# A change to a kernel

A Trainium2 kernel in raw Bass. Each change is traced through the code before it is run; then its result is given, and at the end why.

## The inputs

From the reference program:

~~~python
D_MODEL = 1024
BATCH = 1
SEQ = 256
DEPTH = 1
N_MEM = 256
D_FF = 2816
NORM_EPS = 1e-6
NEG_INF = -1e30
FORCE_SCORE = 1e4
NSA_HEADS = 8
NSA_GROUPS = 2
NSA_HPG = NSA_HEADS // NSA_GROUPS
NSA_HEAD_DIM = 64
CMP_BLOCK = 32
CMP_STRIDE = 16
CMP_HIDDEN = 256
SEL_BLOCK = 64
SEL_TOPK = 16
WINDOW = 512
WIN_QBLOCK = 128
SEL_QCHUNK = 16
REL_BUCKETS = 32
REL_MAX_DIST = 128
DN_HEADS = 4
DN_HEAD_DIM = 128
DN_CONV = 4
DN_CHUNK = 64
X_HEADS = 4
X_HEAD_DIM = 128
N_BRANCH = 3
NSA_Q = NSA_HEADS * NSA_HEAD_DIM
NSA_KV = NSA_GROUPS * NSA_HEAD_DIM
DN_W = DN_HEADS * DN_HEAD_DIM
X_W = X_HEADS * X_HEAD_DIM
IN_SPLITS = (NSA_Q, 6 * NSA_KV, 3 * NSA_HEADS, 3 * DN_W, DN_HEADS, DN_HEADS, DN_W, X_W)
IN_WIDTH = NSA_Q + 6 * NSA_KV + 3 * NSA_HEADS + 3 * DN_W + 2 * DN_HEADS + DN_W + X_W
DEPTH_2 = 2
D_CONV = D_MODEL // 2
D_POOL = D_MODEL // 2
CONV_K = 31
POOL_WINDOWS = (2, 4, 8, 16)
N_POOL_GROUPS = len(POOL_WINDOWS)
POOL_GROUP = D_POOL // N_POOL_GROUPS
N_BRANCHES = 2
def setup_inputs(seed=0):
    out = dict(first_inputs(seed))
    for name, value in second_inputs(seed + 1).items():
        if name != "x":
            out[name + "_2"] = value
    return out
def setup_inputs(seed=0):
    import zlib
    import numpy as np
    out = dict(_drawn_inputs(seed))
    spreads = {}
    factors = {'ffn1_pre_norm': 2.872,
     'ffn1_post_norm': 4.124,
     'cmp_pos_k': 8.0,
     'dn_out_norm': 3.703,
     'mem_norm': 8.0,
     'mix_post_norm': 4.019,
     'ffn2_pre_norm': 4.852,
     'ffn2_post_norm': 6.469,
     'mixer_norm_g_2': 5.493,
     'b_ada_2': 3.068,
     'conv_b_2': 8.0,
     'conv_ln_g_2': 8.0,
     'conv_ln_b_2': 8.0,
     'b_conv_out_2': 8.0,
     'pool_scale_2': 3.626,
     'ffn_norm_g_2': 3.329,
     'b_router_group_2': 8.0,
     'b_router_expert_2': 8.0}
    for name, (base, spread) in spreads.items():
        noise = np.random.default_rng([zlib.crc32(name.encode()), seed]).standard_normal(out[name].shape)
        drawn = base * np.exp(spread * noise) if base else spread * noise
        out[name] = jnp.asarray(drawn.astype(out[name].dtype))
    for name, factor in factors.items():
        out[name] = (out[name] * factor).astype(out[name].dtype)
    return out
~~~

## The kernel

This version passes the check below. Parts that the changes do not touch are left out, as marked.

~~~python
from contextlib import ExitStack
import numpy as np
import concourse.bass as bass
from concourse import mybir
from concourse.alu_op_type import AluOpType as ALU
F32 = mybir.dt.float32
F32R = mybir.dt.float32r
BF16 = mybir.dt.bfloat16
ACT = mybir.ActivationFunctionType
X_AXIS = mybir.AxisListType.X
P = 128
T = 256
QT = T // P
D = 1024
DC = D // P
# ... lines 16 to 19 left out
RAW = 6
# ... lines 21 to 24 left out
HEADS, GROUPS, HPG, DH = 8, 2, 4, 64
# ... lines 26 to 29 left out
BROW = 384
# ... lines 31 to 33 left out
EXPERTS, EGROUPS, EPG, EH = 32, 4, 8, 256
PAIRS = EXPERTS // 2
# ... lines 36 to 64 left out
GU_D = [("gu", 0), ("gu", 1), ("gu", 2), ("gu", 3), ("d", 0), ("gu", 4), ("d", 1), ("gu", 5), ("gu", 6), ("d", 2),
        ("gu", 7), ("d", 3)]
def moe_order():
    out = [("gu", 0, k) for k in range(8)]
    for p in range(1, PAIRS):
        out += [(what, p if what == "gu" else p - 1, k) for what, k in GU_D]
    return out + [("d", PAIRS - 1, k) for k in range(4)]
MOE_ORDER = {t: n for n, t in enumerate(moe_order())}
def moe_place(what, p, k):
# ... lines 74 to 157 stand in the diff
    out += [("dn", m, True) for m in range(8)] + [("z", m, True) for m in range(4)]
    out += [("dv", m, True) for m in range(4)] + [("kv", m, True) for m in range(4)]
    out += [("v", m, True) for m in range(2)] + [("q", m, True) for m in range(4)]
    out += [("memq", m, True) for m in range(4)]
# ... lines 162 to 166 left out
    for l in range(LAYERS):
        out += [(f"a{l}", m, True) for m in range(8)] + [(f"p{l}", m, True) for m in range(4)]
        out += [(f"G{l}", m, False) for m in range(16)]
# ... lines 170 to 173 left out
STREAM = stream()
# ... lines 175 to 179 left out
SIDE, RING = RAW + 2, RAW + 2 + 2 * AHEAD
# ... lines 181 to 184 left out
def ring(l):
    first = START[f"moe{l}"] - 6 * EXPERTS * l
    out = [(first + j) % RAW for j in range(RAW)] + list(range(RAW, SIDE))
# ... lines 188 to 206 left out
PEELED = {"ffn1": 2, "ffn2": 1}
FIRST_F = {"ffn1": 0, "ffn2": FC}
TILES_OF = {"ffn1": 3 * FC, "ffn2": 3 * FC}
def moe_tile(l, what, p, k):
    return START[f"moe{l}"] + moe_place(what, p, k)
def along(value, i, per):
    return value if i is None else value + per * i
def swiglu_steps(eng, stage, step):
# ... lines 215 to 217 left out
    first = 2 + 12 * PEELED[stage]
# ... lines 219 to 248 left out
ADA_AT = {"ffn1": 0, "ffn2": ADA_TILES}
# ... lines 250 to 349 left out
def assign_banks():
    last, open_bank, transposing = [0], [None], [True]
    def event(what, n, part=None):
        if what == "token":
            TOKEN_BANK[n] = 1 - (last[0] if open_bank[0] is None else open_bank[0])
            last[0] = TOKEN_BANK[n]
        elif what == "out_low":
            transposing[0] = False
        elif what == "stream":
            stage, m, _ = STREAM[n]
            if part[0] == 0:
                if stage == "gate" and transposing[0]:
                    FILL_BANK[n] = 1
                elif stage == "w1":
                    FILL_BANK[n] = m // 4
                elif (stage, m) == ("v", 1):
                    FILL_BANK[n] = FILL_BANK[n - 1]
                else:
                    FILL_BANK[n] = 1 - last[0]
                last[0] = FILL_BANK[n]
            open_bank[0] = FILL_BANK[n] if not part[2] or (stage, m) == ("v", 0) else None
    mixer_events(event)
assign_banks()
def program(nc, wstream, ada_d, c_d, consts_d, params_d, x_d, mem_d, rows_d, out_d):
    with ExitStack() as ctx:
        sems = {}
        def s(name):
            name = SHARED.get(name, (name, 0))[0]
            if name not in sems:
                sems[name] = ctx.enter_context(nc.semaphore(name))
            return sems[name]
# ... lines 381 to 413 left out
        work = [ctx.enter_context(nc.psum_tensor(f"work{i}", [P, 512], F32)) for i in range(4)]
# ... lines 415 to 421 left out
        def spread(ap, shape, steps):
            return bass.AP(tensor=ap.tensor, offset=ap.offset, ap=[list(ap.ap[0])] + [[st, n] for st, n in zip(steps, shape)])
# ... lines 424 to 470 left out
        select = sb("select", [P, QT, PAIRS, P], F32R)
        selectT = sb("selectT", [P, PAIRS, T], F32R)
# ... lines 473 to 482 left out
        yshi = sb("yshi", [P, D], F32R)
        yslo = sb("yslo", [P, D], F32R)
        rt = sb("rt", [P, 640])
        halves = sb("halves", [P, QT, PAIRS, 4], F32R)
        identr = sb("identr", [P, P], F32R)
        turned = pair_a[:, 1, :].rearrange("p (f s) -> p f s", f=2)
        overflow = sb("overflow", [1, LAYERS], mybir.dt.int32)
        def tile_loaded(eng, r, i=None, turn=6):
            name = f"loaded{SLOT[r]}"
            eng.wait_ge(s(name), along(after(name, 16 * USES[r]), i, 16 * (turn // (RING if of_experts(r) else RAW))))
        EVAC = {}
        for r, (stage, what, _) in enumerate(STREAM):
            if stage.rstrip("01") in ("memk", "dn", "z", "dv", "q", "kv", "memq", "gate", "a", "p", "G") or (
                    (stage, what) in (("memv", 2), ("memv", 3), ("v", 1))):
# ... lines 497 to 505 stand in the diff
                    gu = [moe_place("gu", p, k) for k in range(8)]
                    d = [moe_place("d", p, k) for k in range(4)]
                    unit(2 * p + j, gu, d, i)
            pair(0, None)
            with eng.Fori(0, PAIRS - 2) as i:
                pair(1, i)
            pair(PAIRS - 1, None)
        block = ctx.enter_context(nc.Block())
        @block.sync
        def _(sp):
# ... lines 516 to 519 left out
            def load(r, i=None):
                q = BEFORE[r]
                l = int(STREAM[r][0][-1]) if of_experts(r) else None
                if l is not None and SLOT[r] >= RAW and (q is None or q < START[f"moe{l}"]):
                    if SLOT[r] >= SIDE:
                        sp.wait_ge(s("pe_tile"), SPLITS[last_split(l, (SLOT[r] - SIDE) % AHEAD)] + 1)
                    else:
                        sp.wait_ge(s("pe_tile"), START[f"pool{l}"] + 1)
                elif q in NUMBER:
                    sp.wait_ge(s("lo_done"), along(NUMBER[q] + 1, i, 6))
                elif q is not None:
                    sp.wait_ge(s("pe_tile"), along(q + 1, i, RING))
                turn = RING if l is not None else RAW
                src = wstream[r] if i is None else wstream[bass.ds(r + turn * i, 1)].rearrange("o p c -> (o p) c")
                sp.dma_start(tiles[SLOT[r]][:], src).then_inc(s(f"loaded{SLOT[r]}"), 16)
            def load_ada(a, i=None):
                if a >= ADA_RING:
                    sp.wait_ge(s("ada_done"), along(a - ADA_RING + 1, i, ADA_RING))
                src = ada_d[a] if i is None else ada_d[bass.ds(a + ADA_RING * i, 1)].rearrange("o p c -> (o p) c")
# ... lines 539 to 547 left out
            while r < len(STREAM):
                stage = STREAM[r][0]
                if stage in TILES_OF and r == START[stage] + RAW:
                    turns = (TILES_OF[stage] - RAW) // 6
                    first = ADA_AT.get(stage)
                    if first is not None:
                        if stage == "ffn2":
                            sp.wait_ge(s("pe_tile"), START["wout"])
# ... lines 556 to 584 left out
        def _(pool):
            pool.wait_ge(s("pe_tile"), 2)
            pool.dma_start(mem_in[:, :], mem_d.rearrange("p c t -> p (c t)")).then_inc(s("mem_loaded"), 16)
            pool.wait_ge(s("pe_tile"), 10)
# ... lines 589 to 597 left out
            for l in range(LAYERS):
                pool.wait_ge(s("flag_ready"), l + 1)
                with pool.If(pool.value_load(overflow[0:1, l:l + 1], min_val=0, max_val=1) > 0):
                    def unit(u, gu, d, i):
                        if u > 0:
                            pool.wait_ge(s(f"spare_free{l}"), along(u, i, 2))
                        half = slice(512 * (u % 2), 512 * (u % 2) + 512)
# ... lines 605 to 616 left out
        def _(pe):
# ... lines 618 to 649 left out
            def hold(bank, n):
                if bank in reader:
                    pe.wait_ge(s(reader[bank][0]), after(*reader[bank]))
                for _ in range(n):
                    pe.matmul(work[bank][:, :], zero[:, :], spread(zero[:, 0:1], (512,), (0,)), start=True, stop=True)
# ... lines 655 to 665 left out
            def tile_ready(r, i=None, turn=6):
                if r in NUMBER:
                    pe.wait_ge(s("lo_done"), along(NUMBER[r] + 1, i, turn))
                    return whi[NUMBER[r] % AHEAD], wlo[NUMBER[r] % AHEAD]
                tile_loaded(pe, r, i, turn)
                return tiles[SLOT[r]], None
# ... lines 672 to 689 left out
                        mm.then_inc(s("pe_tile"), 1)
# ... lines 691 to 699 left out
                            mm.then_inc(s("pe_tile"), 1)
# ... lines 701 to 707 left out
                    mm.then_inc(s("pe_tile"), 1)
# ... lines 709 to 713 left out
                mm.then_inc(s("pe_tile"), 1)
# ... lines 715 to 724 left out
                mm.then_inc(s("pe_tile"), 1)
            def stream_part(r, a, b, last):
                stage, m, _ = STREAM[r]
# ... lines 728 to 738 left out
                if stage == "w1":
                    w = tiles[SLOT[r]]
                    for k in range(a // 2, b // 2):
                        jj, half = k // 2, k % 2
# ... lines 743 to 761 left out
                    mm.then_inc(s("pe_tile"), 1)
# ... lines 763 to 768 left out
                mm.then_inc(s("pe_tile"), 1)
            def out_tiles(stage, ready, count, k, hold_last, hold_after):
                for n in range(DC):
                    r = START[stage] + n
                    half, m2 = n // 4, n % 4
# ... lines 774 to 782 left out
                    mm.then_inc(s("pe_tile"), 1)
# ... lines 784 to 792 left out
            def swiglu(stage, out_reader, out_count):
                claim(["acc"], out_reader, out_count)
                clear([acc[:, b * 512:(b + 1) * 512] for b in range(4)])
                base = FIRST_F[stage]
# ... lines 797 to 825 left out
                    mm.then_inc(s("pe_tile"), 1)
# ... lines 827 to 1112 left out
            for l in range(LAYERS):
# ... lines 1114 to 1124 left out
                for m in range(16):
                    feature_tile(START[f"G{l}"] + m, hhi, hlo, m % 4)
# ... lines 1127 to 1136 left out
                h, lo = tile_ready(START[f"pool{l}"])
                for m in range(DC):
                    a = slice(m * P, (m + 1) * P)
                    mm = product(acc_c[:, m, :], [((h[:, a], lo[:, a]), (phi[:, m // 2, :], plo[:, m // 2, :]))])
                mm.then_inc(s("pe_tile"), 1)
# ... lines 1142 to 1154 left out
                mm.then_inc(s("router_mm"), 1)
                claim(["acc"], "ht_low", 4 * (l + 1))
                for b in range(QT * DC):
# ... lines 1158 to 1163 stand in the diff
                pe.matmul(work[1][:, 0:32], upper, m0, start=True, stop=True)
                pe.matmul(work[1][:, 32:64], ones, m0, start=True, stop=False)
                pe.matmul(work[1][:, 32:64], upper, m1, start=False, stop=True)
# ... lines 1167 to 1171 left out
                claim(range(4), "y_low", 2 * PAIRS * (l + 1))
                with pe.If(pe.value_load(overflow[0:1, l:l + 1], min_val=0, max_val=1) > 0):
                    def unit(u, gu, d, i):
# ... lines 1175 to 1193 left out
                pe.wait_ge(s("slots_ready"), 4 * l + 1)
                base = PAIRS * l
                tok_hi = hhi[:, :, :].rearrange("p c t -> p (c t)")
                tok_lo = hlo[:, :, :].rearrange("p c t -> p (c t)")
                def gather(bank, c, sel):
                    for j, tok in enumerate((tok_hi, tok_lo)):
                        for q in range(QT):
# ... lines 1201 to 1253 stand in the diff
                                           w[:, e * 512:(e + 1) * 512], start=(k == 0), stop=(k == DC - 1),
# ... lines 1255 to 1276 stand in the diff
                            mm = pe.matmul(work[2 + half][own, :], turned[:, f, own], w[:, e * 512:(e + 1) * 512],
                                           start=(f == 0), stop=(f == 1), skip_group_check=True)
# ... lines 1279 to 1296 stand in the diff
        def _(act):
            done = [0, 0]
            def hi(n, i=None, turn=6):
                if n >= len(SPLITS):
                    return
                tile_loaded(act, SPLITS[n], i, turn)
                if n in SPLIT_AFTER:
                    act.wait_ge(s("pe_tile"), SPLIT_AFTER[n] + 1)
                elif n >= AHEAD:
                    act.wait_ge(s("pe_tile"), along(SPLITS[n - AHEAD] + 1, i, turn))
                act.activation(whi[n % AHEAD][:], tiles[SLOT[SPLITS[n]]][:], ACT.Copy).then_inc(s("hi_done"), 1)
            def evac(r, out, bank, func=ACT.Copy):
                act.wait_ge(s("pe_tile"), r + 1)
# ... lines 1310 to 1315 left out
            def square(j, src):
                a = slice(j * 512, (j + 1) * 512)
# ... lines 1318 to 1322 left out
            def squares_ffn(n, end):
                for j in range(4):
                    if j < 3:
                        act.wait_ge(s("ffn_out"), 3 * n + j + 1)
                    else:
                        act.wait_ge(s("pe_tile"), end)
# ... lines 1329 to 1340 left out
            def high_h(part, chunks=range(DC)):
                for c in chunks:
                    act.wait_ge(s("hf_done"), DC * HF_INDEX[part] + c + 1)
                    act.activation(hhi[:, c, :], hf[:, c, :], ACT.Copy).then_inc(s("h_high"), 1)
# ... lines 1345 to 1366 left out
            def swiglu(stage):
                base = FIRST_F[stage]
                def step(r, what, f, i):
                    if r < START[stage] + TILES_OF[stage] - 1:
                        hi(NUMBER[r] + AHEAD, i, 12)
                    if what == "u":
                        act.wait_ge(s("pe_tile"), along(r + 1, i, 12))
# ... lines 1374 to 1410 left out
            for q in range(QT):
                act.wait_ge(s("pe_tile"), START["memv"] + 4)
                act.activation(vmem[:, q, :], work[2 + q][:, :], ACT.Copy).then_inc(s("tile_evac"), 1)
# ... lines 1414 to 1433 left out
            for n, (stage, m) in enumerate([("dn", m) for m in range(8)] + [("z", m) for m in range(4)]
# ... lines 1435 to 1444 left out
                if n == 0:
                    act.wait_ge(s("dn_absz"), after("dn_absz", 1))
                    act.activation(sm[:, 32:40], sm[:, 24:32], ACT.Exp, scale=-1.0).then_inc(s("act_chain"), 1)
# ... lines 1448 to 1471 left out
            def event(what, n, part=None):
# ... lines 1473 to 1485 left out
                        act.wait_ge(s("pe_tile"), n + 1)
# ... lines 1487 to 1505 left out
                elif what == "z":
                    act.wait_ge(s("dn_z_mm"), n)
                    act.activation(dn_z[:, :], acc[:, 0:8 * P], ACT.Copy).then_inc(s("dn_z"), 1)
# ... lines 1509 to 1514 left out
                elif what == "vw":
                    act.wait_ge(s("dn_vw_mm"), after("dn_vw_mm", 1))
                    act.activation(dn_vn[:, 0:4 * P], acc[:, 0:4 * P], ACT.Copy).then_inc(s("dn_vw"), 1)
                    act.activation(dn_w, acc[:, 4 * P:8 * P], ACT.Copy, scale=-1.0).then_inc(s("dn_vw"), 1)
                elif what == "state":
                    act.wait_ge(s("dn_state_mm"), after("dn_state_mm", 1))
                    act.activation(dn_s, work[2][:, :], ACT.Copy).then_inc(s("dn_state"), 1)
                elif what == "v1":
                    act.wait_ge(s("dn_v1_mm"), after("dn_v1_mm", 1))
                    act.activation(dn_vn[:, 4 * P:8 * P], work[3][:, :], ACT.Copy).then_inc(s("dn_v1"), 1)
# ... lines 1525 to 1530 left out
                elif what == "hidden":
                    for v in range(2):
                        act.wait_ge(s("pe_tile"), START["w1"] + 4 * (v + 1))
# ... lines 1534 to 1541 left out
                elif what == "cmp_mm":
                    act.wait_ge(s("cmp_mm"), 1)
                    act.wait_ge(s("att_pads"), 1)
                    act.activation(kcmp[:, 0:NCMP], work[0][:, 0:NCMP], ACT.Copy).then_inc(s("cmp_kv"), 1)
                    for j in range(HPG):
                        act.activation(vcmp[32 * j:32 * j + NCMP, :, j, :],
                                       work[0][32 * j:32 * j + NCMP, 64:64 + 2 * DH].rearrange("p (g d) -> p g d", d=DH),
                                       ACT.Copy).then_inc(s("cmp_kv"), 1)
# ... lines 1550 to 1553 left out
                elif what == "cmp_turn":
                    act.wait_ge(s("pct_mm"), 1)
                    act.activation(pt[:, 0:512], work[0][:, :], ACT.Copy).then_inc(s("pct_ready"), 1)
                elif what == "transposes":
# ... lines 1558 to 1561 left out
                    act.activation(pt[:, r * 512:(r + 1) * 512], work[0][:, :], ACT.Copy).then_inc(s("pt_ready"), 1)
# ... lines 1563 to 1573 left out
            for n in range(12):
                hi(NUMBER[START["branch"] + n] + AHEAD)
                if n % 3 == 2:
                    act.wait_ge(s("merged"), n // 3 + 1)
                    m = 2 * (n // 3)
                    act.activation(hhi[:, m:m + 2, :], hf[:, m:m + 2, :], ACT.Copy).then_inc(s("merged_high"), 1)
            root_table()
            for m in range(DC):
                if m >= 4:
                    act.wait_ge(s("pe_tile"), START["wout"] + m + 1)
# ... lines 1584 to 1596 left out
            for l in range(LAYERS):
# ... lines 1598 to 1618 left out
                for m in range(16):
# ... lines 1620 to 1627 left out
                    if m == SPLIT_G:
                        act.wait_ge(s("ln_scaled"), l + 1)
                        for c in range(4):
                            a = act.activation(yconv[:, c, :], yconv[:, c, :], ACT.Silu, bias=col(f"ln_b{l}", c),
                                               scale=col(f"ln_g{l}", c))
                        a.then_inc(s("y_silu"), 1)
                        act.wait_ge(s("y_silu"), l + 1)
                        act.activation(yhi[:, :, :], yconv[:, :, :], ACT.Copy).then_inc(s("y_high"), 1)
                hi(NUMBER[START[f"pool{l}"]] + AHEAD)
                for m in range(4):
                    hi(NUMBER[START[f"conv{l}"] + m] + AHEAD)
                    act.wait_ge(s("mixed"), 4 * l + m + 1)
                    act.activation(hhi[:, 2 * m:2 * m + 2, :], hf[:, 2 * m:2 * m + 2, :], ACT.Copy
# ... lines 1641 to 1652 left out
                for b in range(4):
                    act.wait_ge(s("ht_mm"), 4 * l + b + 1)
                    act.activation(hhi[:, 2 * b:2 * b + 2, :].rearrange("p c t -> p (c t)"),
                                   acc[:, b * 512:(b + 1) * 512], ACT.Copy).then_inc(s("ht_high"), 1)
# ... lines 1657 to 1660 left out
                with act.If(act.value_load(overflow[0:1, l:l + 1], min_val=0, max_val=1) > 0):
                    def unit(u, gu, d, i):
                        act.wait_ge(s(f"spare_up{l}"), along(u + 1, i, 2))
                        act.activation(pair_a[:, :, :].rearrange("p f t -> p (f t)"), work[2][:, :], ACT.Silu
                                       ).then_inc(s(f"spare_silu{l}"), 1)
# ... lines 1666 to 1701 stand in the diff
            roots(k)
        @block.vector
        def _(dve):
# ... lines 1705 to 1709 left out
            def lo(n, i=None, turn=6):
                if n >= len(SPLITS):
                    return
                dve.wait_ge(s("hi_done"), along(n + 1, i, turn))
                dve.tensor_tensor(wlo[n % AHEAD][:], tiles[SLOT[SPLITS[n]]][:], whi[n % AHEAD][:].bitcast(F32),
                                  ALU.subtract).then_inc(s("lo_done"), 1)
            def variance(k, n, times=1.0, src=None):
                dve.wait_ge(s("norm_sum"), k + 1)
                dve.tensor_scalar(var[:], src if src is not None else work[0][:, 0:T], times ** 2 / n,
                                  times ** 2 * EPS, ALU.mult, ALU.add).then_inc(s("norm_var"), 1)
# ... lines 1720 to 1732 left out
            def rest_chunk(part, c):
                dve.wait_ge(s("h_high"), DC * H_INDEX[part] + c + 1)
                dve.tensor_tensor(hlo[:, c, :], hf[:, c, :], hhi[:, c, :].bitcast(F32), ALU.subtract
# ... lines 1736 to 1749 left out
            def modulated(part, src, scale):
                for c in range(DC + 2):
                    if c < DC:
                        scaled_chunk(c, src, scale).then_inc(s("scaled"), 1)
# ... lines 1754 to 1780 left out
            def add_branch(n, gain):
                for j in range(5):
                    if j < 4:
                        scaled_pair(j, lambda m: acc_c[:, m, :], gain).then_inc(s("branch_part"), 1)
                    if j > 0:
                        dve.wait_ge(s("branch_part"), 4 * n + j)
                        c = slice(2 * j - 2, 2 * j)
                        dve.tensor_tensor(xT[:, c, :], xT[:, c, :], hf[:, c, :], ALU.add).then_inc(s("x_ready"), 1)
# ... lines 1789 to 1798 left out
            def swiglu(stage):
                base = FIRST_F[stage]
# ... lines 1801 to 1805 left out
                def step(r, what, f, i):
# ... lines 1807 to 1825 left out
                    dve.wait_ge(s("silu_done"), along(base + f + 1, i, 4))
# ... lines 1827 to 1897 left out
            def flatten():
                evacuated(dve, "kv", 1)
                halves = flat.rearrange("p v j (g c) -> p v j g c", g=GROUPS)
                for v in range(2):
                    for g in range(GROUPS):
                        for jp in range(2):
                            base = kvT[DH * g:DH * g + DH, v, jp:jp + 1]
# ... lines 1905 to 2136 left out
                dve.wait_ge(s("pe_tile"), r + 1)
# ... lines 2138 to 2168 left out
            for l in range(LAYERS):
# ... lines 2170 to 2229 left out
                dve.scalar_tensor_tensor(yconv[:], spread(work[0][:, 0:1], (4, T), (0, 1)), -1.0 / 512, yconv[:],
                                         ALU.mult, ALU.add).then_inc(s("ln_centred"), 1)
# ... lines 2232 to 2236 left out
                for m in range(SPLIT_G, 16):
                    lo(NUMBER[START[f"pool{l}"]] + m - SPLIT_G)
                    if m == SPLIT_G:
                        dve.wait_ge(s("y_high"), l + 1)
                        dve.tensor_tensor(ylo[:], yconv[:], yhi[:].bitcast(F32), ALU.subtract).then_inc(s("y_ready"), 1)
                lo(NUMBER[START[f"pool{l}"]] + AHEAD)
                dve.wait_ge(s("pe_tile"), START[f"pool{l}"] + 1)
# ... lines 2244 to 2248 left out
                for m in range(4):
                    lo(NUMBER[START[f"conv{l}"] + m] + AHEAD)
                    dve.wait_ge(s("pe_tile"), START[f"conv{l}"] + m + 1)
# ... lines 2252 to 2258 left out
                    dve.tensor_tensor(hf[:, c, :], hf[:, c, :], gate2[:, c, :], ALU.add).then_inc(s("mixed"), 1)
# ... lines 2260 to 2262 left out
                for m in range(DC):
                    if m >= 4:
                        dve.wait_ge(s("pe_tile"), START[f"wout{l}"] + m + 1)
# ... lines 2266 to 2274 left out
                dve.tensor_tensor(rl, work[1][:, 0:72].rearrange("p (q f) -> p q f", q=QT),
                                  spread(par(f"router_b{l}"), (QT, 36), (0, 1)), ALU.add).then_inc(s("router_read"), 1)
# ... lines 2277 to 2314 left out
                for b in range(4):
                    dve.wait_ge(s("ht_high"), 4 * l + b + 1)
                    dve.tensor_tensor(hlo[:, 2 * b:2 * b + 2, :].rearrange("p c t -> p (c t)"),
                                      acc[:, b * 512:(b + 1) * 512],
                                      hhi[:, 2 * b:2 * b + 2, :].rearrange("p c t -> p (c t)").bitcast(F32),
                                      ALU.subtract).then_inc(s("ht_low"), 1)
                dve.wait_ge(s("rank_mm"), l + 1)
                own(dve.tensor_tensor(rt[:, 448:512], work[1][:, 0:64], rt[:, 384:448], ALU.mult))
                dve.tensor_reduce(rt[:, 592:593], work[1][:, 64:96], X_AXIS, ALU.max).then_inc(s("rank_read"), 1)
                dve.tensor_scalar(rt[:, 448:512], rt[:, 448:512], -1.0, None, ALU.add).then_inc(s("ranks"), 1)
# ... lines 2325 to 2327 left out
                def chosen(n, q):
                    return dve.tensor_tensor(select[:, q, n, :].rearrange("p n (j c) -> p (n j) c", j=2),
# ... lines 2330 to 2333 left out
                for q in range(QT):
                    ins = chosen(slice(0, 2), q)
                ins.then_inc(s("slots_ready"), 1)
                dve.wait_ge(s("router_exp"), 2 * l + 2)
                own(dve.tensor_reduce(rt[:, 150:152], v3(80, 4), X_AXIS, ALU.add))
                own(dve.scalar_tensor_tensor(rt[:, 152:154], rt[:, 148:150], 1.0, rt[:, 150:152], ALU.add, ALU.mult))
                own(dve.reciprocal(rt[:, 154:156], rt[:, 152:154]))
                own(dve.tensor_tensor(v3(192, 8), v3(192, 8), spread(rt[:, 148:149], (QT, 8), (1, 0)), ALU.mult))
                own(dve.tensor_tensor(rt[:, 120:136], rt[:, 120:136], rt[:, 192:208], ALU.add))
# ... lines 2343 to 2345 left out
                own(dve.tensor_copy(halves[:, :, :, 0:2], share))
                own(dve.tensor_tensor(halves[:, :, :, 2:4], share, halves[:, :, :, 0:2].bitcast(F32), ALU.subtract))
# ... lines 2348 to 2350 left out
                with dve.If(dve.value_load(overflow[0:1, l:l + 1], min_val=0, max_val=1) > 0):
                    def unit(u, gu, d, i):
                        if u > 0:
                            dve.wait_ge(s(f"spare_free{l}"), along(u, i, 2))
                        for q in range(QT):
                            c = rt[:, 512 + 32 * q + u:513 + 32 * q + u] if i is None else \
                                rt[:, bass.ds(512 + 32 * q + u + 2 * i, 1)]
# ... lines 2358 to 2363 left out
                        dve.wait_ge(s(f"spare_act{l}"), along(2 * u + 1, i, 4))
                        dve.tensor_tensor(pair_b[:], pair_b[:], spread(work[1][:, 0:1], (2, T), (0, 1)), ALU.mult
                                          ).then_inc(s(f"spare_act{l}"), 1)
# ... lines 2367 to 2373 stand in the diff
                    elif what == "rest":
# ... lines 2375 to 2408 stand in the diff
            k = 7 + 3 * LAYERS
            rstd_row(k)
            for j in range(4):
# ... lines 2412 to 2473 left out
def host_stream(a):
# ... lines 2475 to 2486 left out
    for r, (stage, m, _) in enumerate(STREAM):
        l = int(stage[-1]) if stage[-1] in "01" and stage not in ("ffn1", "w1") else 0
        name = stage.rstrip("01") if stage not in ("ffn1", "w1") else stage
        if name == "moe":
# ... lines 2491 to 2494 left out
            else:
                rows = slice(k * P, (k + 1) * P)
                out[r] = np.concatenate(np.concatenate([g[:, rows], u[:, rows]], axis=2), axis=1)
        elif name in ("ffn1", "ffn2"):
# ... lines 2499 to 2545 left out
def kernel(**inputs):
# ... lines 2547 to 2556 left out
    rows = nc.dram_tensor("bias_rows_d", (HEADS, P, BROW), F32, kind="Internal").ap()
# ... lines 2558 to 2562 left out
~~~

## The check

Each version is built for the chip and then run in the instruction-level simulator with its race detector on. The run must end, and the outputs must be finite and agree with the reference within bounds. A version can fail by a data race, a semaphore race, a deadlock, NaN or inf, wrong values, a read of memory that it has not written, or a refusal by the build. The simulator fills memory that was never written with NaN and refuses most reads of bytes that still belong to an earlier tile.

## Change 1, to the kernel above

~~~diff
--- before.py
+++ after.py
@@ -74,84 +74,72 @@
     return MOE_ORDER[(what, p, k)]
 FOURS = PAIRS // 2
 MOE_TURN = 48
-def moe_events(eng, event):
-    def turn(p, i):
+def moe_events(event):
+    def turn(p):
         d, scatter, gather = p >= 1, p >= 2, p // 2 + 1 < FOURS
-        event("gu", p, 0, i)
+        event("gu", p, 0)
         if p == 0:
-            event("rest", 0, 1, i)
-        elif p == 1:
-            event("W", 0, 0, i)
-        event("gu", p, 1, i)
-        if p < 2:
-            event("V", p, 0, i)
+            event("rest", 0, 1)
+        event("gu", p, 1)
         if d:
-            event("T", p - 1, 0, i)
+            event("T", p - 1, 0)
         if scatter:
-            event("S", p - 2, 0, i)
-        event("gu", p, 2, i)
+            event("S", p - 2, 0)
+        event("gu", p, 2)
         if p == 0:
-            event("rest", 0, 2, i)
-        if p < 2:
-            event("V", p, 1, i)
-        event("gu", p, 3, i)
+            event("rest", 0, 2)
+        event("V", p, 0)
+        event("gu", p, 3)
         if gather:
-            event("G", p, 0, i)
-        if p == 0:
-            event("V", p, 2, i)
+            event("G", p, 0)
         if d:
-            event("d", p - 1, 0, i)
-        event("gu", p, 4, i)
-        if p == 0:
-            event("V", p, 3, i)
+            event("d", p - 1, 0)
+        event("gu", p, 4)
         if gather:
-            event("G", p, 1, i)
+            event("G", p, 1)
         if d:
-            event("d", p - 1, 1, i)
-        event("gu", p, 5, i)
-        if p == 0:
-            event("V", p, 4, i)
+            event("d", p - 1, 1)
+        event("gu", p, 5)
         if scatter:
-            event("S", p - 2, 1, i)
-        event("gu", p, 6, i)
-        if p == 0:
-            event("V", p, 5, i)
+            event("S", p - 2, 1)
+        event("gu", p, 6)
         if gather:
-            event("G", p, 2, i)
+            event("G", p, 2)
         if scatter:
-            event("S", p - 2, 2, i)
+            event("S", p - 2, 2)
         if d:
-            event("d", p - 1, 2, i)
-        event("gu", p, 7, i)
-        event("A", p, 0, i)
+            event("d", p - 1, 2)
+        event("gu", p, 7)
+        event("A", p, 0)
         if d:
-            event("d", p - 1, 3, i)
+            event("d", p - 1, 3)
         if gather:
-            event("G", p, 3, i)
+            event("G", p, 3)
         if d:
-            event("Y", p - 1, 0, i)
+            event("Y", p - 1, 0)
+            event("Y", p - 1, 1)
     for c in range(DC):
-        event("first", 0, c, None)
-    event("rest", 0, 0, None)
-    turn(0, None)
-    turn(1, None)
-    with eng.Fori(0, (PAIRS - 4) // 4) as i:
-        for p in range(2, 6):
-            turn(p, i)
-    turn(PAIRS - 2, None)
-    turn(PAIRS - 1, None)
-    event("T", PAIRS - 1, 0, None)
+        event("first", 0, c)
+    event("rest", 0, 0)
+    for p in range(PAIRS):
+        turn(p)
+    event("T", PAIRS - 1, 0)
+    event("d", PAIRS - 1, 0)
+    event("d", PAIRS - 1, 1)
+    event("S", PAIRS - 2, 0)
+    event("S", PAIRS - 2, 1)
+    event("Y", PAIRS - 1, 0)
+    event("S", PAIRS - 2, 2)
+    event("d", PAIRS - 1, 2)
+    event("d", PAIRS - 1, 3)
+    event("Y", PAIRS - 1, 1)
     for j in range(3):
-        event("S", PAIRS - 2, j, None)
-    for j in range(4):
-        event("d", PAIRS - 1, j, None)
-    event("Y", PAIRS - 1, 0, None)
-    for j in range(3):
-        event("S", PAIRS - 1, j, None)
+        event("S", PAIRS - 1, j)
 G_ACT = {0: 1, 1: 2, 3: 3}
 G_ACT_ALL, G_DVE_ALL = DC // 2 + 3 * (PAIRS - 2), DC // 2 + PAIRS - 2
 S_PART = ((0, 3), (3, 6), (6, 8))
 CHOSEN = (0, 1, 2, 5)
+S_LAST = [(PAIRS - 2, DC // 2 - 1)] + [(PAIRS - 1, m) for m in (1, 3, 5)]
 def stream():
     out = [("ffn1", w, True) for w in swiglu_order(FC)]
     out += [("memk", m, True) for m in range(4)] + [("memv", m, True) for m in range(4)]
@@ -497,9 +485,9 @@
                 EVAC[r] = len(EVAC)
         def evacuated(eng, stage, m):
             eng.wait_ge(s("tile_evac"), EVAC[START[stage] + m] + 1)
-        def gather_read(eng, l, p, i):
-            eng.wait_ge(s("g_high"), along(G_ACT_ALL * l + DC // 2 + 3 * p, i, 12))
-            eng.wait_ge(s("g_copy"), along(G_DVE_ALL * l + DC // 2 + p, i, 4))
+        def gather_read(eng, l, p):
+            eng.wait_ge(s("g_high"), G_ACT_ALL * l + DC // 2 + 3 * p)
+            eng.wait_ge(s("g_copy"), G_DVE_ALL * l + DC // 2 + p)
         def spare_units(eng, unit):
             def pair(p, i):
                 for j in range(2):
@@ -1158,6 +1146,7 @@
                     mm = pe.transpose(acc[:, b * P:(b + 1) * P], hf[:, b % DC, (b // DC) * P:(b // DC + 1) * P], ident)
                     if b % 4 == 3:
                         mm.then_inc(s("ht_mm"), 1)
+                hold(1, 13)
                 pe.wait_ge(s("mask_ready"), l + 1)
                 claim([1], "rank_read", l + 1)
                 m0, m1 = rt[:, 384:416], rt[:, 416:448]
@@ -1201,53 +1190,44 @@
                             mm = pe.matmul(work[bank][:, 0:T], tok[:, q * D + c * P:q * D + (c + 1) * P],
                                            sel(q), start=(j + q == 0), stop=(j + q == 2), skip_group_check=True)
                     mm.then_inc(s("g_mm"), 1)
-                def event(what, p, k, i):
+                def event(what, p, k):
                     if what == "first":
                         if k >= 4:
                             done = s("g_high") if k % 2 == 0 else s("g_copy")
                             pe.wait_ge(done, (G_ACT_ALL, G_DVE_ALL)[k % 2] * l + (k - 4) // 2 + 1)
                         gather(k % 4, k, lambda q: select[:, q, 0:2, :].rearrange("p n t -> p (n t)"))
-                    elif what == "W":
-                        pe.wait_ge(s("selectT_ready"), 8 * l + 5)
-                        for n in range(PAIRS):
-                            for q in range(QT):
-                                mm = pe.matmul(work[2][:, 4 * n:4 * n + 4], select[:, q, n, :], halves[:, q, n, :],
-                                               start=(q == 0), stop=(q == QT - 1))
-                        mm.then_inc(s("wslot_mm"), 1)
                     elif what == "V":
-                        r = 6 * p + k
-                        if r == 6:
-                            pe.wait_ge(s("wslot_read"), 2 * (l + 1))
-                        elif r > 1:
-                            pe.wait_ge(s("selectT_ready"), 8 * l + r - 1)
-                        if r in CHOSEN:
-                            pe.wait_ge(s("slots_ready"), 4 * l + CHOSEN.index(r) + 1)
-                        for j in range(2):
-                            for q in range(QT):
-                                mm = pe.matmul(work[2 + r % 2][:, j * T + q * P:j * T + (q + 1) * P],
-                                               select[:, q, 2 * r + j, :], identr[:], start=True, stop=True)
+                        if p == 0:
+                            pe.wait_ge(s("g_copy"), G_DVE_ALL * l + DC // 2)
+                            pe.wait_ge(s("slots_ready"), 4 * l + 2)
+                        else:
+                            pe.wait_ge(s("act_turned"), base + p)
+                        if p == 1:
+                            pe.wait_ge(s("slots_ready"), 4 * (l + 1))
+                        for q in range(QT):
+                            pe.matmul(work[1][:, q * P:(q + 1) * P], select[:, q, p, :], identr[:],
+                                      start=True, stop=True)
+                        for q in range(QT):
+                            mm = pe.matmul(work[1][:, T:T + 4], select[:, q, p, :], halves[:, q, p, :],
+                                           start=(q == 0), stop=(q == QT - 1))
                         mm.then_inc(s("selectT_mm"), 1)
                     elif what == "G":
-                        if p + k == 0:
-                            pe.wait_ge(s("slots_ready"), 4 * l + 2)
-                            pe.wait_ge(s("g_copy"), G_DVE_ALL * l + DC // 2)
+                        if k == 0:
+                            pe.wait_ge(s("selectT_ready"), base + p + 1)
+                            pe.wait_ge(s("wslot_read"), 2 * (base + p + 1))
                         elif k == 3:
-                            pe.wait_ge(s("g_copy"), along(G_DVE_ALL * l + DC // 2 + p + 1, i, 4))
+                            pe.wait_ge(s("g_copy"), G_DVE_ALL * l + DC // 2 + p + 1)
                         else:
-                            pe.wait_ge(s("g_high"), along(G_ACT_ALL * l + DC // 2 + 3 * p + k, i, 12))
-                        if p > 0 and k == 0:
-                            pe.wait_ge(s("act_turned"), along(base + p, i, 4))
+                            pe.wait_ge(s("g_high"), G_ACT_ALL * l + DC // 2 + 3 * p + k)
                         n = 2 * (p // 2 + 1)
-                        gather(1, 4 * (p % 2) + k, lambda q: (
-                            select[:, q, n:n + 2, :] if i is None else
-                            select[:, q, bass.ds(n + 4 * i, 2), :]).rearrange("p n t -> p (n t)"))
+                        gather(1, 4 * (p % 2) + k, lambda q: select[:, q, n:n + 2, :].rearrange("p n t -> p (n t)"))
                     elif what == "gu":
                         if k == 0 and p % 2 == 0:
-                            gather_read(pe, l, p, i)
+                            gather_read(pe, l, p)
                         if k == 0:
-                            pe.wait_ge(s("mprod"), along(base + p, i, 4))
+                            pe.wait_ge(s("mprod"), base + p)
                         r = moe_tile(l, "gu", p, k)
-                        w, _ = tile_ready(r, i, MOE_TURN)
+                        w, _ = tile_ready(r)
                         for e in range(2):
                             a = (2 * (p % 2) + e) * SLOTS
                             mm = pe.matmul(work[0][SLOTS * e:SLOTS * e + SLOTS, :], xg[:, p // 2 % 2, k, a:a + SLOTS],
@@ -1255,22 +1235,23 @@
                                            skip_group_check=True)
                         mm.then_inc(s("pe_tile"), 1)
                     elif what == "T":
-                        pe.wait_ge(s("mprod"), along(base + p + 1, i, 4))
-                        pe.wait_ge(s("act_turned"), along(base + p, i, 4))
+                        pe.wait_ge(s("mprod"), base + p + 1)
+                        pe.wait_ge(s("act_turned"), base + p)
                         if p < PAIRS - 2:
-                            pe.wait_ge(s("g_high"), along(G_ACT_ALL * l + DC // 2 + 3 * (p + 1), i, 12))
+                            pe.wait_ge(s("g_high"), G_ACT_ALL * l + DC // 2 + 3 * (p + 1))
+                        else:
+                            pe.wait_ge(s("selectT_ready"), base + p + 1)
+                            pe.wait_ge(s("wslot_read"), 2 * (base + p + 1))
                         for f in range(2):
                             mm = pe.transpose(work[1][:, T + f * P:T + (f + 1) * P], pair_b[:, 0, f * P:(f + 1) * P], ident)
                         mm.then_inc(s("turn_mm"), 1)
                     elif what == "d":
                         if k == 0:
-                            pe.wait_ge(s("act_turned"), along(base + p + 1, i, 4))
-                            if p >= 1:
-                                pe.wait_ge(s("y_low"), along(2 * (base + p), i, 8))
-                            else:
-                                pe.wait_ge(s("selectT_ready"), 8 * (l + 1))
+                            pe.wait_ge(s("act_turned"), base + p + 1)
+                        if p >= 1 and k % 2 == 0:
+                            pe.wait_ge(s("y_low"), 2 * (base + p) - 1 + k // 2)
                         r = moe_tile(l, "d", p, k)
-                        w, _ = tile_ready(r, i, MOE_TURN)
+                        w, _ = tile_ready(r)
                         half, f = k // 2, k % 2
                         for e in range(2):
                             own = slice(SLOTS * e, SLOTS * e + SLOTS)
@@ -1279,18 +1260,19 @@
                         mm.then_inc(s("pe_tile"), 1)
                     elif what == "S":
                         if k == 0:
-                            pe.wait_ge(s("y_low"), along(2 * (base + p) + 2, i, 8))
-                        sel = (selectT[:, p, :] if i is None else
-                               selectT[:, bass.ds(p + 4 * i, 1), :].rearrange("p o t -> p (o t)"))
+                            pe.wait_ge(s("y_low"), 2 * (base + p) + (1 if p == PAIRS - 1 else 2))
+                        sel = selectT[:, p, :]
                         for m in range(*S_PART[k]):
+                            if p == PAIRS - 1 and m == DC // 2:
+                                pe.wait_ge(s("y_low"), 2 * (base + p) + 2)
                             for y in (yshi, yslo):
                                 mm = pe.matmul(acc_c[:, m, :], y[:, m * P:(m + 1) * P], sel, start=False,
                                                stop=False, skip_group_check=True)
-                            if p == PAIRS - 1 and m in (1, 3, 5):
+                            if (p, m) in S_LAST:
                                 mm.then_inc(s("s_last"), 1)
                         if k == 2:
                             mm.then_inc(s("s_mm"), 1)
-                moe_events(pe, event)
+                moe_events(event)
             norm_sum(7 + 3 * LAYERS)
             norm_row(7 + 3 * LAYERS, 0)
         @block.scalar
@@ -1666,36 +1648,35 @@
                     spare_units(act, unit)
                     act.wait_ge(s(f"spare_free{l}"), EXPERTS)
                 base = PAIRS * l
-                def event(what, p, k, i):
+                def event(what, p, k):
                     if what == "first" and k % 2 == 0:
                         act.wait_ge(s("g_mm"), DC * FOURS * l + k + 1)
                         act.activation(xg[:, 0, k, :], work[k % 4][:, 0:T], ACT.Copy).then_inc(s("g_high"), 1)
                     elif what == "V":
-                        r = 6 * p + k
-                        act.wait_ge(s("selectT_mm"), 8 * l + r + 1)
-                        act.activation(selectT[:, 2 * r:2 * r + 2, :].rearrange("p c t -> p (c t)"),
-                                       work[2 + r % 2][:, :], ACT.Copy).then_inc(s("selectT_ready"), 1)
+                        act.wait_ge(s("selectT_mm"), base + p + 1)
+                        act.activation(selectT[:, p, :], work[1][:, 0:T], ACT.Copy).then_inc(s("selectT_ready"), 1)
                     elif what == "G" and k in G_ACT:
-                        act.wait_ge(s("g_mm"), along(DC * FOURS * l + DC + 4 * p + k + 1, i, 16))
+                        act.wait_ge(s("g_mm"), DC * FOURS * l + DC + 4 * p + k + 1)
                         act.activation(xg[:, (p // 2 + 1) % 2, 4 * (p % 2) + k, :], work[1][:, 0:T], ACT.Copy
                                        ).then_inc(s("g_high"), 1)
                     elif what == "A":
-                        act.wait_ge(s("pe_tile"), along(moe_tile(l, "gu", p, 7) + 1, i, MOE_TURN))
+                        act.wait_ge(s("pe_tile"), moe_tile(l, "gu", p, 7) + 1)
                         act.activation(pair_a[:, 0, :], work[0][:, 0:T], ACT.Silu).then_inc(s("msilu"), 1)
                     elif what == "T":
-                        act.wait_ge(s("turn_mm"), along(base + p + 1, i, 4))
+                        act.wait_ge(s("turn_mm"), base + p + 1)
                         act.activation(pair_a[:, 1, :], work[1][:, T:2 * T], ACT.Copy).then_inc(s("act_turned"), 1)
                     elif what == "Y":
-                        act.wait_ge(s("pe_tile"), along(moe_tile(l, "d", p, 3) + 1, i, MOE_TURN))
-                        if p > 0:
-                            act.wait_ge(s("s_mm"), along(base + p, i, 4))
+                        act.wait_ge(s("pe_tile"), moe_tile(l, "d", p, 2 * k + 1) + 1)
+                        if p == 0:
+                            act.wait_ge(s("wslot_read"), 2 * (base + 1))
+                        elif p == PAIRS - 1 and k == 0:
+                            act.wait_ge(s("s_last"), len(S_LAST) * l + 1)
                         else:
-                            act.wait_ge(s("wslot_read"), 2 * (l + 1))
-                        w = rt[:, 576 + p:577 + p] if i is None else rt[:, bass.ds(576 + p + 4 * i, 1)]
-                        for half in range(2):
-                            act.activation(yshi[:, half * 512:(half + 1) * 512], work[2 + half][:, :], ACT.Copy,
-                                           scale=w).then_inc(s("y_high_moe"), 1)
-                moe_events(act, event)
+                            act.wait_ge(s("s_mm"), base + p)
+                        w = rt[:, 576 + p:577 + p]
+                        act.activation(yshi[:, k * 512:(k + 1) * 512], work[2 + k][:, :], ACT.Copy,
+                                       scale=w).then_inc(s("y_high_moe"), 1)
+                moe_events(event)
                 root_table()
             k = 7 + 3 * LAYERS
             squares_x(3 + 2 * LAYERS)
@@ -2367,7 +2348,7 @@
                     spare_units(dve, unit)
                     dve.wait_ge(s(f"spare_free{l}"), EXPERTS)
                 base = PAIRS * l
-                def event(what, p, k, i):
+                def event(what, p, k):
                     if what == "first" and k % 2 == 1:
                         dve.wait_ge(s("g_mm"), DC * FOURS * l + k + 1)
                         dve.tensor_copy(xg[:, 0, k, :], work[k % 4][:, 0:T]).then_inc(s("g_copy"), 1)
@@ -2375,34 +2356,32 @@
                         for q in range(QT):
                             ins = chosen(slice(2 * CHOSEN[k + 1], (2 * CHOSEN[k + 2]) if k < 2 else PAIRS), q)
                         ins.then_inc(s("slots_ready"), 1)
-                    elif what == "W":
-                        dve.wait_ge(s("wslot_mm"), l + 1)
+                    elif what == "V":
+                        dve.wait_ge(s("selectT_mm"), base + p + 1)
                         for j in range(2):
                             rows = slice(64 * j, 64 * j + 64)
-                            dve.tensor_reduce(rt[rows, 576:576 + PAIRS],
-                                              spread(work[2][rows, j:j + 1], (PAIRS, 2), (4, 2)), X_AXIS, ALU.add
+                            dve.tensor_reduce(rt[rows, 576 + p:577 + p], spread(work[1][rows, T + j:T + j + 1], (2,), (2,)), X_AXIS, ALU.add
                                               ).then_inc(s("wslot_read"), 1)
                     elif what == "G" and k not in G_ACT:
-                        dve.wait_ge(s("g_mm"), along(DC * FOURS * l + DC + 4 * p + k + 1, i, 16))
+                        dve.wait_ge(s("g_mm"), DC * FOURS * l + DC + 4 * p + k + 1)
                         dve.tensor_copy(xg[:, (p // 2 + 1) % 2, 4 * (p % 2) + k, :], work[1][:, 0:T]
                                         ).then_inc(s("g_copy"), 1)
                     elif what == "A":
-                        dve.wait_ge(s("msilu"), along(base + p + 1, i, 4))
+                        dve.wait_ge(s("msilu"), base + p + 1)
                         dve.tensor_tensor(pair_b[:, 0, :], work[0][:, T:2 * T], pair_a[:, 0, :], ALU.mult
                                           ).then_inc(s("mprod"), 1)
                     elif what == "Y":
                         if p == 0:
-                            dve.wait_ge(s("wslot_read"), 2 * (l + 1))
-                        w = rt[:, 576 + p:577 + p] if i is None else rt[:, bass.ds(576 + p + 4 * i, 1)]
-                        for half in range(2):
-                            c = slice(half * 512, (half + 1) * 512)
-                            dve.wait_ge(s("y_high_moe"), along(2 * (base + p) + half + 1, i, 8))
-                            dve.scalar_tensor_tensor(yslo[:, c], work[2 + half][:, :], w, yshi[:, c].bitcast(F32),
-                                                     ALU.mult, ALU.subtract).then_inc(s("y_low"), 1)
-                moe_events(dve, event)
+                            dve.wait_ge(s("wslot_read"), 2 * (base + 1))
+                        w = rt[:, 576 + p:577 + p]
+                        c = slice(k * 512, (k + 1) * 512)
+                        dve.wait_ge(s("y_high_moe"), 2 * (base + p) + k + 1)
+                        dve.scalar_tensor_tensor(yslo[:, c], work[2 + k][:, :], w, yshi[:, c].bitcast(F32),
+                                                 ALU.mult, ALU.subtract).then_inc(s("y_low"), 1)
+                moe_events(event)
                 for j in range(4):
                     if j < 3:
-                        dve.wait_ge(s("s_last"), 3 * l + j + 1)
+                        dve.wait_ge(s("s_last"), len(S_LAST) * l + j + 2)
                     else:
                         dve.wait_ge(s("s_mm"), PAIRS * (l + 1))
                     residual_pair(j, lambda m: mod_col(l, 5, m))
~~~

### Trace

1. Hunks in order.
 - `moe_events`: the engine argument, the `Fori` and `W` go. `V` becomes one event per pair, `Y` gets two halves, and the tail is reordered.
 - `S_LAST`: four `s_last` marks per layer.
 - `gather_read`: the loop index is dropped.
 - PE: `hold(1, 13)` is added on bank 1 before `mask_ready`.
 - PE events: `V` writes `work[1][:, 0:T]` and `[T:T+4]`. New waits appear in `G`, `T`, `d` and `S` on `selectT_ready`, `wslot_read`, `y_low`.
 - ACT: `V` copies bank 1 into `selectT[:, p, :]`; `Y` takes one half.
 - DVE: `V` reduces into `rt[rows, 576+p]`; `Y` takes one half; the residual waits use `len(S_LAST)`.

2. Does PE tile order still match `MOE_ORDER`? `GU_D` is gu0 gu1 gu2 gu3 d0 gu4 d1 gu5 gu6 d2 gu7 d3. A turn emits gu0..gu3, d0, gu4, d1, gu5, gu6, d2, gu7, d3. Turn 0 has only eight gu, and the tail gives d0, d1, d2, d3 with S between them. The `pe_tile` values hold. `tile_ready(r)` is now called with the real r, so `16 * USES[r]` is that tile's own count. The lines defining `USES` are left out.

3. Does `hold(1, 13)` overwrite router logits? `hold` waits `reader[1]` first, and the old next user was `claim([1], "rank_read", l + 1)`, which has to respect the same reader. The logits are read by DVE with `router_read`. The bodies of `claim` and the router claim are left out. The rank matmuls follow on the same queue and start with `start=True`, so the zeros do not survive into them.

4. Are `V(0)`'s operands ready? It reads `select[:, q, 0, :]` and `halves[:, q, 0, :]`. PE waits `slots_ready >= 4l+2`. The second increment is DVE's `rest 0`, issued after both `own(...)` writes of `halves`. The body of `own` is left out, yet the helper wraps each dependent DVE op. `V(1)` waits `4*(l+1)`, which covers slices 2:4, 4:10 and 10:16, so every later pair and G up to n = 14 is covered. G(0) needs 2:4, covered by `V(0)`'s wait.

5. Is bank 1 free for `V(p)`?
 - p = 0: `g_copy >= G_DVE_ALL*l + 4` means gathers 1 and 5 of bank 1 are evacuated.
 - p = 7: T(6), earlier on PE, waited `g_high` DC//2 + 3*7 (G(6,3) read). G(6,3) itself waited for `g_copy` of k = 2. V(7) waits `act_turned >= base+7`, ACT's read of T(6).
 - p = 14: T(13) waited 3*14 = 42 beyond DC//2, which is exactly `G_ACT_ALL`.
 - p = 15: T(14) waited `selectT_ready >= base+15` and `wslot_read >= 2*(base+15)`, so V(14) is read, and then V(15) waits `act_turned >= base+15`.
 All four trips close.

6. What follows V in the bank? For p < 14, `G(p,0)` waits `selectT_ready >= base+p+1` and both `wslot_read` increments. For 14 and 15, T does. Accumulation: both identity products are `start=True, stop=True`, then the `halves` pair starts at q = 0 and adds q = 1 at T:T+4. The PSUM page says `first_mm` clears bits, not data, so the finished 0:256 columns survive and the pair sums properly.

7. Shapes: `spread(work[1][rows, T+j:T+j+1], (2,), (2,))` reads columns T+j and T+j+2, the high and low parts of share j. The output `[64, 1]` matches the existing `rt[:, 592:593]` reduction pattern. DVE may read PSUM, and one PSUM input is used. Slots 64j..64j+63 take share j, as the old `W` did.

8. ACT and DVE both wait `selectT_mm >= base+p+1`, then ACT reads `work[1][:, 0:T]` and DVE `work[1][rows, T+j...]`. Are they ordered? No line orders them; they may read one bank together. The Trainium skill (PSUM — Partial Sum Buffer) says two engines reading one bank and quadrant at once collide on the chip. Columns are disjoint, neither access writes the bank, and the outputs `selectT` and `rt` differ. As a data race by bytes there is nothing; as a bank conflict it stands on the chip. Whether the simulator's detector counts read against read is not shown. This remains open.

9. `wslot_read` before use: ACT `Y(p)` reads `rt[:, 576+p]`. PE waited `wslot_read` at G(p,0), or at T(14), T(15), before d(p), and ACT waits d(p)'s `pe_tile`. p = 0 also waits directly. DVE's own read follows `y_high_moe`, which carries the same chain.

10. `selectT` before `S(p)`: the same G/T waits precede S on PE. S(0) in turn 2 follows G(0,0). Good.

11. `Y` halves and d. d(p,0) waits `y_low >= 2*(base+p)-1`, the first half of p-1 (bank 2). d(p,2) waits `2*(base+p)` (bank 3). For p = 0, banks 2 and 3 were evacuated before gu(0,0) by `gather_read`. ACT Y(p,k) waits d tile 2k+1, and `s_mm >= base+p`, meaning S(p-1,2) is done with `yshi`. DVE writes `yslo` after `y_high_moe`, so its WAR is covered too.

12. Tail. PE: T15, d0, d1, S(14,0), S(14,1), S(14,2), d2, d3, S(15). ACT Y(15,0) waits `s_last >= 4l+1`, incremented at (14, m = 3) by the `yslo` matmul. That is the last reader of columns 0:512 of both arrays. Y(15,1) waits `s_mm >= base+15`. S(15,0) waits `y_low` 2*(base+15)+1, and m = 4 waits +2. Residual j = 0, 1, 2 wait 4l+2, 3, 4, the marks at m = 1, 3, 5; j = 3 waits `s_mm`. Could S(14,0) lack both halves of Y(14)? It waits 2*(base+14)+2, so no.

13. Deadlock: in turn p, ACT does T(p-1), V, G0, G1, A, G3, Y0, Y1; DVE does V, G2, A, Y0, Y1. PE issues T(p-1) before V and V before G0. DVE reaches V(p) after Y(p-2,1), whose producers d(p-2) and S(p-3) lie in turn p-1. At the end, Y(15,0) needs d1 and S(14,1), both ahead of the first PE wait on it. No cycle.

14. Semaphore totals change: `wslot_read` 32 per layer, `selectT_ready` 16 per layer, `s_last` 4. The waits on `wslot_read` and `selectT_ready` use base = PAIRS*l consistently, those on `s_last` use `len(S_LAST) * l`, and each is incremented by one engine. The `SHARED` table is left out.

15. Weighing: data orderings, counts and the tail close. The riskiest new access is `V` in bank 1, closed against PE by `pe.wait_ge(s("wslot_read"), 2 * (base + p + 1))` beside `selectT_ready`. The only unresolved item is the unordered ACT/DVE read pair of step 8, a possible bank conflict (B) if reads are counted. With no byte conflict, the forecast leans to a pass with that reservation.

Verdict before the run: it passes the check (chance of passing: 60 in 100).

### Result

The version failed with a data race.

~~~text
PsumBankConflict: PSUM bank conflict (core 0): Activation READ(work1) and the earlier DVE READ(work1) both use PSUM bank 5, partitions 0-31, and nothing orders them: the earlier instruction is DVE instruction #1078 and engine Activation is only synchronized with DVE instructions through #1073.
Prior Instruction I-16225 : DVE TensorReduce wait:S[selectT_mm]>=1 out=[dt.float32@rt_set+576:[[640, 64], [1, 1]]] in=[dt.float32@work1_set+256:[[512, 64], [2, 2]]] op=AluOpType.add axis=AxisListType.X  update:S[wslot_read]++1
Current Instruction I-13325 : ACT Activation wait:S[selectT_mm]>=1 out=[dt.float32r@selectT_set:[[4096, 128], [1, 256]]] in=[dt.float32@work1_set:[[512, 128], [1, 256]], 0, 1, 0] func=ActivationFunctionType.Copy  update:S[selectT_ready]++1
~~~

## Trying a fix

Step 8 found this fault: the Activation copy and the earlier DVE TensorReduce (#1078) both read `work1`, PSUM bank 5, after `selectT_mm >= 1`. Activation knows DVE only through #1073. One read must wait for the other; DVE following `selectT_ready` does it for every pair.

~~~diff
--- before.py
+++ after.py
@@ -2358,5 +2358,5 @@
                         ins.then_inc(s("slots_ready"), 1)
                     elif what == "V":
-                        dve.wait_ge(s("selectT_mm"), base + p + 1)
+                        dve.wait_ge(s("selectT_ready"), base + p + 1)
                         for j in range(2):
                             rows = slice(64 * j, 64 * j + 64)
~~~

ACT's copy increments `selectT_ready` once per pair, after its own wait on `selectT_mm`, so the reductions follow both the matmuls and the copy. ACT's `V(p)` needs nothing from DVE's `V(p)`, so no cycle arises. Later bank 1 writes still wait for `wslot_read`. A second fault may lie in the reordered tail or left-out bodies such as `hold`, but the printed counts close. Chance of passing: 83 in 100.

The patched version passed the check.

The run bears out the missing order between the two reads: the `V` pair now passes. It does not test a chip, on which the patched version was not run. The patch cures the fault by putting DVE's reductions after ACT's copy; having ACT wait for `wslot_read` instead would also order them. The forecast counts `hold` among the left-out bodies, but its `pe.matmul(work[bank][:, :], zero[:, :]` is printed.

## Why change 1 failed

The deciding rule goes by bank and quadrant and counts a read against a read; the message applies it, and the Trainium skill (PSUM — Partial Sum Buffer) states it. Before the change `W` and `V` were separate fills with one reader each: DVE for `W`, ACT for `V`. On a chip, reads that overlap raise `PSUM_COLLISION` and mostly return wrong data. Whether these two overlap in time was not run.

The trace in hindsight. Step 8 found the exact pair and wrote "No line orders them", then left it open with "Whether the simulator's detector counts read against read is not shown." Step 15 turned that into a pass. The check demands freedom from data races, and the PSUM page cited in step 8 includes reads against reads in its collision rule. That made a failure over the unordered pair the safer forecast. Step 15's "With no byte conflict" decided by the wrong unit, after step 8 had already said of the pair that "as a bank conflict it stands on the chip".

The `A` event shows the contrast: ACT reads `work[0][:, 0:T]` and DVE reads `work[0][:, T:2 * T]`, and DVE waits for `msilu` before its read.

To carry over. When a change lets two of TensorE, ScalarE and VectorE access the same quadrant of one PSUM bank, check that the accesses are ordered with each other, a read against a read included, since disjoint columns of one bank and quadrant still collide.
